# A change to a kernel

A Trainium2 kernel in Tile for eight cores. Each change is traced through the code before it is run; then its result is given, and at the end why.

## The inputs

From the reference program:

~~~python
D_MODEL = 1024
BATCH = 1
SEQ = 512
DEPTH = 2
HEAD_DIM = 64
BLK = 128
GRID_W = 64
WIN_HEADS = 4
WIN_KV_HEADS = 2
WINDOW = 128
MLA_HEADS = 4
MLA_Q_RANK = 256
MLA_KV_RANK = 128
MLA_NOPE = 64
MLA_ROPE = 32
MLA_V = 64
AX_HEADS = 4
AX_KV_HEADS = 2
DIFF_HEADS = 4
DIFF_QK = 32
DIFF_V = 64
A_COLS = (WIN_HEADS + 2 * WIN_KV_HEADS) * HEAD_DIM
B_COLS = MLA_Q_RANK + MLA_KV_RANK + MLA_ROPE
C_COLS = (AX_HEADS + 2 * AX_KV_HEADS) * HEAD_DIM
D_COLS = DIFF_HEADS * (4 * DIFF_QK + DIFF_V)
N_IN = A_COLS + B_COLS + C_COLS + D_COLS
D_MIX = WIN_HEADS * HEAD_DIM + MLA_HEADS * MLA_V + AX_HEADS * HEAD_DIM + DIFF_HEADS * DIFF_V
D_FF = 2816
ROPE_BASE = 10000.0
NORM_EPS = 1e-5
NEG_INF = -1e30
kernel_name = "hybrid_parallel_heads_deepnorm_encoder"
_drawn_inputs = setup_float32
def setup_float32(seed: int = 0) -> dict:
    key = jax.random.key(0)
    ks = jax.random.split(key, 20)
    f32 = jnp.float32
    beta = (8 * DEPTH) ** -0.25
    def nrm(k, shape, scale):
        return jax.random.normal(k, shape, f32) * scale
    return {
        "x": nrm(ks[0], (BATCH, SEQ, D_MODEL), 1.0),
        "w_in": nrm(ks[1], (DEPTH, D_MODEL, N_IN), D_MODEL ** -0.5),
        "win_sink": nrm(ks[2], (DEPTH, WIN_HEADS), 0.5),
        "mla_q_norm": 1.0 + nrm(ks[3], (DEPTH, MLA_Q_RANK), 0.02),
        "mla_w_uq": nrm(ks[4], (DEPTH, MLA_Q_RANK, MLA_HEADS * (MLA_NOPE + MLA_ROPE)), MLA_Q_RANK ** -0.5),
        "mla_kv_norm": 1.0 + nrm(ks[5], (DEPTH, MLA_KV_RANK), 0.02),
        "mla_w_ukv": nrm(ks[6], (DEPTH, MLA_KV_RANK, MLA_HEADS * (MLA_NOPE + MLA_V)), MLA_KV_RANK ** -0.5),
        "ax_q_norm": 1.0 + nrm(ks[7], (DEPTH, HEAD_DIM), 0.02),
        "ax_k_norm": 1.0 + nrm(ks[8], (DEPTH, HEAD_DIM), 0.02),
        "diff_lambda": nrm(ks[9], (DEPTH, 4, DIFF_QK), 0.1),
        "diff_subln": 1.0 + nrm(ks[10], (DEPTH, DIFF_V), 0.02),
        "w_out": nrm(ks[11], (DEPTH, D_MIX, D_MODEL), beta * D_MIX ** -0.5),
        "ffn_w_gu": nrm(ks[12], (DEPTH, 2, D_MODEL, 2 * D_FF), D_MODEL ** -0.5),
        "ffn_w_down": nrm(ks[13], (DEPTH, 2, D_FF, D_MODEL), beta * D_FF ** -0.5),
        "ln_g": 1.0 + nrm(ks[14], (DEPTH, 3, D_MODEL), 0.02),
        "ln_b": nrm(ks[15], (DEPTH, 3, D_MODEL), 0.02),
    }
def setup_float32(seed=0):
    import zlib
    import numpy as np
    out = dict(_drawn_inputs(seed))
    spreads = {}
    factors = {'win_sink': 8.0,
     'mla_q_norm': 8.0,
     'mla_kv_norm': 8.0,
     'ax_q_norm': 8.0,
     'ax_k_norm': 8.0,
     'diff_lambda': 4.214,
     'diff_subln': 8.0}
    for name, (base, spread) in spreads.items():
        noise = np.random.default_rng([zlib.crc32(name.encode()), seed]).standard_normal(out[name].shape)
        drawn = base * np.exp(spread * noise) if base else spread * noise
        out[name] = __import__('jax').numpy.asarray(drawn.astype(out[name].dtype))
    for name, factor in factors.items():
        out[name] = (out[name] * factor).astype(out[name].dtype)
    return out
def setup_inputs():
    return {k: jnp.asarray(v).astype(jnp.bfloat16) for k, v in setup_float32(0).items()}
~~~

## The kernel

This version passes the check below. Parts that the changes do not touch are left out, as marked.

~~~python
import math
import ml_dtypes
import numpy as np
import concourse.bass as bass
from concourse import mybir
F32 = mybir.dt.float32
F16 = mybir.dt.float16
BF16 = mybir.dt.bfloat16
ACT = mybir.ActivationFunctionType
OP = mybir.AluOpType
AX = mybir.AxisListType
NCORE = 8
GROUPS = [list(range(NCORE))]
S = 512
D = 1024
DFF = 2816
FF = DFF // NCORE
OWN = S // NCORE
NCH = 2
CT = OWN // NCH
CN = CT * NCORE
KT = D // 128
# ... lines 23 to 34 left out
def _host_tables():
# ... lines 36 to 49 left out
    for r in range(NCORE):
        sl = slice(r * OWN, (r + 1) * OWN)
# ... lines 52 to 73 left out
    cb = np.zeros((128, 9, 128), np.float32)
# ... lines 75 to 84 left out
    cb[0, 8] = 1.0
# ... lines 86 to 92 left out
class Kern:
# ... lines 94 to 96 left out
        self.const = es(tc.sbuf_pool(name="const", bufs=1))
# ... lines 98 to 102 left out
    def pbig(self):
        return self.big.tile([128, 512], F32, name="pb", tag="pb")
# ... lines 105 to 112 left out
    def exchange(self, dst, src, **kw):
        with self.tc.collective(replica_groups=GROUPS, shared_outs=[dst], sems=1) as cc:
            inc = cc.remote_dma_broadcast_einops(dst, src, remote_sem=cc.sems[0], **kw)
            cc.wait_inc(cc.sems[0], inc, acquire=[dst])
    def constants_a(self):
        nc = self.nc
        self.tabs = _host_tables()
        self.idb = self.const.tile([128, 128], BF16, name="idb")
# ... lines 121 to 123 left out
    def constants_b(self):
        nc, ins = self.nc, self.ins
        dist_a, dist_d, rope, sel, c16, cb = self.tabs
# ... lines 127 to 130 left out
        self.cb = self.const.tile([128, 9, 128], BF16, name="cb")
        self.c16 = self.const.tile([128, 7, 128], F16, name="c16")
        self.tab_a = self.const.tile([64, 512], BF16, name="tab_a")
        self.tab_d = self.const.tile([64, 512], F16, name="tab_d")
        self.rope = self.const.tile([128, 4, OWN], F32, name="rope")
        self.sel = self.const.tile([128, 4, 2, 96], F16, name="sel")
        self.vec = vec = self.const.tile([128, 128], BF16, name="vec")
        self.row = row = self.const.tile([1, 264], BF16, name="row")
# ... lines 139 to 149 left out
        load(self.cb[:].rearrange("p a b -> p (a b)"), nc.inline_tensor(cb, name="tab_cb")[:, :])
# ... lines 151 to 153 left out
        load(self.tab_d[:], nc.inline_tensor(dist_d, name="tab_dd")[bass.ds(pid * OWN, OWN), :])
        load(self.sel[:].rearrange("p a b c -> p (a b c)"), nc.inline_tensor(sel, name="tab_sel")[:, :])
        self.ident = self.c16[:, 0, :]
        self.ident_half = self.c16[:, 1, :]
        self.stack = self.c16[:, 2, 0:64]
        self.epsb = self.const.tile([128, 1], F32, name="epsb")
        nc.vector.memset(self.epsb[:], EPS)
# ... lines 161 to 168 stand in the diff
        nc.vector.tensor_copy(vb[:], pv[:])
        vt = self.const.tile([128, 128], F32, name="vt")
        nc.vector.tensor_copy(vt[:], vb[:])
        self.vt = vt
        pr = self.psmall()
        nc.tensor.matmul(pr[:, 0:4], self.cb[:, 5, :], vb[:, 102:106], start=True, stop=True)
        vr = self.const.tile([128, 4], F32, name="vr")
        nc.vector.tensor_copy(vr[:], pr[:, 0:4])
        self.axt = []
        for l in range(2):
            a = self.const.tile([128, 4, OWN], F32, name=f"axt{l}")
            for j in range(2):
# ... lines 181 to 183 left out
                nc.vector.tensor_scalar(a[:, 2 * j, :], self.rope[:, 2, :], gc, sc, OP.mult, OP.mult)
                nc.vector.tensor_scalar(a[:, 2 * j + 1, :], self.rope[:, 3, :], gr, sc, OP.mult, OP.mult)
            self.axt.append(a)
        pb = self.psmall()
        nc.tensor.matmul(pb[:, 0:264], self.cb[0:1, 8, :], row[:], start=True, stop=True)
        bc = self.const.tile([128, 264], F32, name="bc")
        nc.vector.tensor_copy(bc[:], pb[:, 0:264])
        sink = self.const.tile([128, 2], F32, name="sink")
# ... lines 192 to 194 left out
        nsink = self.const.tile([128, 2], F32, name="nsink")
        nc.vector.tensor_scalar(nsink[:], sink[:], -1.0, None, OP.mult)
        self.sink, self.nsink = sink, nsink
        lp = bc[:, 8:264].rearrange("p (l a b d) -> p l a b d", l=2, a=2, b=2)
        pr_ = self.const.tile([128, 2, 2, 32], F32, name="lamprod")
        nc.vector.tensor_tensor(pr_[:], lp[:, :, :, 0, :], lp[:, :, :, 1, :], OP.mult)
        ls = self.const.tile([128, 2, 2], F32, name="lamsum")
        nc.vector.tensor_reduce(out=ls[:], in_=pr_[:], axis=AX.X, op=OP.add)
        le = self.const.tile([128, 2, 2], F32, name="lamexp")
        nc.scalar.activation(le[:], ls[:], ACT.Exp)
        lamv = self.const.tile([128, 2], F32, name="lamv")
        sub = self.const.tile([128, 2], F32, name="sublng")
# ... lines 207 to 214 left out
    def evac_on(self, which, out, in_):
        if which:
            self.nc.scalar.copy(out, in_)
        else:
            self.nc.vector.tensor_copy(out, in_)
# ... lines 220 to 275 left out
    def prep_small(self, l, w):
# ... lines 277 to 289 left out
        uv = self.wp.tile([128, 256], BF16, name=f"uv{l}", tag="uv")
# ... lines 291 to 300 left out
    def warm(self, n):
        ps = self.psmall()
        for _ in range(n):
            self.nc.tensor.matmul(ps[:], self.zero[:, 0:128], self.zero[:], start=True, stop=True)
    def prep_rot(self, l, w):
        nc = self.nc
        rot = self.rot
        sv = w["in"][:, :, 896:1312].rearrange("p k (a h e) -> p k a h e", h=2, e=16)
        dv = rot[:, :, 32:448].rearrange("p k (a h e) -> p k a h e", h=2, e=16)
        for k in range(KT):
            for h in range(2):
                nc.vector.tensor_copy(dv[:, k, :, h, :], sv[:, k, :, 1 - h, :])
        nc.vector.tensor_copy(rot[:, :, 0:32], w["in"][:, :, 896:928])
        w["rot"] = rot
# ... lines 315 to 318 left out
    def start_x2(self):
        nc = self.nc
        self.X = self.new_x()
# ... lines 322 to 324 left out
        xs = []
# ... lines 326 to 331 left out
    def new_xs(self, c):
        return self.act.tile([128, KT, CT], F16, name="xs", tag=f"xs{c}", bufs=1)
    def gather_x(self, c, xs):
        xg = self.act.tile([128, NCORE, KT * CT], F16, name="xg", tag=f"xg{c}", bufs=1)
        self.exchange(xg[:], xs[:].rearrange("p k t -> p (k t)"), repeat="R p f -> S p R f")
        return xg
    def new_x(self):
        return [self.act.tile([128, KT, CT], F32, name="X", tag=f"X{c}") for c in range(NCH)]
    def gu(self, xg, W, h, m):
        nc = self.nc
        m0, mn = FFM[m]
        xv = xg[:].rearrange("p r (k t) -> p r k t", k=KT)
# ... lines 344 to 350 left out
        sl = self.act.tile([128, CN], F32, name="sl", tag="sl")
# ... lines 352 to 355 left out
    def down(self, W, h, ys, mps):
        nc = self.nc
        for mp in mps:
            pd = self.pbig()
            for mm in range(2):
                m = 2 * mp + mm
                for kk, (k0, kn) in enumerate(FFM):
                    nc.tensor.matmul(pd[:, mm * CN:(mm + 1) * CN], W[1][0:kn, kk, m * 128:(m + 1) * 128], h[0:kn, kk, :],
                                     start=(kk == 0), stop=(kk == 2))
            self.evac_on(mp % 2, ys[:, :, 2 * mp:2 * mp + 2, :].rearrange("p s m t -> p m s t"),
                         pd[:].rearrange("p (m s t) -> p m s t", m=2, s=NCORE))
    def scatter(self, ys):
        rv = self.act.tile([128, NCORE, KT * CT], F16, name="rv", tag="rv")
        self.exchange(rv[:], ys[:].rearrange("p s m t -> p s (m t)"), rearrange="R p S f -> S p R f")
        return rv
    def red(self, rv, c):
        p = self.psmall()
        for r in range(NCORE):
            self.nc.tensor.matmul(p[:, 0:KT * CT], self.ident_half, rv[:, r, :], start=(r == 0), stop=(r == NCORE - 1))
        return self.ln_begin(p[:, 0:KT * CT].rearrange("p (k t) -> p k t", k=KT), c)
    def ln_begin(self, y, c):
        nc, T = self.nc, CT
        z = self.act.tile([128, KT, T], F32, name="z", tag="z")
        nc.vector.scalar_tensor_tensor(z[:], self.X[c][:], ALPHA, y, OP.mult, OP.add)
        sb = self.act.tile([128, 2, KT, T], BF16, name="sb", tag="sb")
        nc.scalar.activation(sb[:, 1], z[:], ACT.Square)
        nc.vector.tensor_copy(sb[:, 0], z[:])
        return z, sb
    def ln_stats(self, st):
        nc, T = self.nc, CT
        z, sb = st
        ps = self.psmall()
        for k in range(KT):
            nc.tensor.matmul(ps[:, 0:2 * T], self.cb[:, 1, :], sb[:, :, k, :], start=(k == 0), stop=(k == KT - 1))
        return z, ps
    def ln_fin(self, st, c, l, i, Xn, out16, xl=None):
        nc, T = self.nc, CT
        z, ps = st
        sv = self.act.tile([128, 3, T], F32, name="st", tag="st")
        bt = lambda a: a.unsqueeze(1).to_broadcast([128, KT, T])
        li = (l * 3 + i) * KT
        bg = lambda o: self.vt[:, o + li:o + li + KT].unsqueeze(2).to_broadcast([128, KT, T])
        nc.scalar.activation(sv[:, 0, :], ps[:, 0:T], ACT.Square)
        zc = self.act.tile([128, KT, T], F32, name="zc", tag="zc")
        nc.vector.tensor_tensor(zc[:], z[:], bt(ps[:, 0:T]), OP.subtract)
        nc.vector.tensor_tensor(sv[:, 1, :], ps[:, T:2 * T], sv[:, 0, :], OP.subtract)
        self.rsqrt(sv[:, 2, :], sv[:, 1, :])
        nc.vector.tensor_tensor(zc[:], zc[:], bg(0), OP.mult)
# ... lines 404 to 416 stand in the diff
        ys = [self.act.tile([128, NCORE, KT, CT], F16, name="ys", tag="ys") for _ in range(2)]
# ... lines 418 to 423 stand in the diff
        self.pump(next(pm), self.gu(xg[1], W, h[1], 0))
        self.down(W, h[0], ys[0], range(4))
        rv0 = self.scatter(ys[0])
        if mid is not None:
            mid()
        self.pump(next(pm), self.gu(xg[1], W, h[1], 1))
# ... lines 430 to 451 stand in the diff
        pQ = [None, None]
        B = {}
        def proj(p, slot, c, c0, w_, lo, o=None):
            n = KT * (2 if lo else 1)
            i = 0
            o = slot * T + c * CT if o is None else o
            for part in ((xh, xl) if lo else (xh,)):
                for k in range(KT):
                    nc.tensor.matmul(p[:, o:o + CT], w_[:, k, c0:c0 + 128], part[c][:, k, :],
                                     start=(i == 0), stop=(i == n - 1))
                    i += 1
# ... lines 463 to 470 stand in the diff
            for slot, c0 in enumerate((0, 128, 1440, 1568)):
                proj(pQ[c], slot, c, c0, win, False, slot * CT)
        def proj_q2(c):
            for slot, c0, ww, lo in ((4, 512, win, True), (5, 640, win, True), (6, 928, win, False), (7, 1056, win, False),
                                     (8, 64, rot, False), (9, 192, rot, False)):
                proj(pQ[c], slot, c, c0, ww, lo, slot * CT)
# ... lines 477 to 479 left out
        sq_ = lambda c, a, b: pQ[c][:, a * CT:b * CT]
        def scaled(n, out, in_, sc):
            nc.scalar.mul(out, in_, sc)
        def q_ad(c):
            n = 0
            for g in range(2):
                ps_ = slice(64 * g, 64 * g + 64)
                for i in range(2):
                    scaled(n, QA[c][ps_, g, i, :], pQ[c][64 * i:64 * i + 64, g * CT:(g + 1) * CT], 0.125)
                    n += 1
            for hh in range(2):
                for m in range(2):
                    ps_ = slice(64 * hh + 32 * m, 64 * hh + 32 * m + 32)
# ... lines 493 to 500 stand in the diff
            B["sqq", c], B["cqs", c] = sqq, cqs
        def q_sq2(c):
            cqs = B["cqs", c]
            for k in range(2):
                g_ = self.vt[:, 96 + 2 * l + k:97 + 2 * l + k]
                nc.vector.scalar_tensor_tensor(cqs[:, 1, k, :], sq_(c, 4 + k, 5 + k), g_, cqs[:, 0, k, :], OP.mult, OP.subtract)
        def q_stats(c):
            sqq = B["sqq", c]
            ps = self.psmall()
            for k in range(2):
                nc.tensor.matmul(ps[:, 0:CT], self.cf[:, 0, :], sqq[:, k, :], start=(k == 0), stop=(k == 1))
            nc.tensor.matmul(ps[:, CT:3 * CT], self.cf[:, 2, :], sqq[:, 2:4, :], start=True, stop=True)
            rq = m1.tile([128, 3, CT], F32, name="rq", tag=f"rq{c}")
            self.rsqrt(rq[:].rearrange("p a t -> p (a t)"), ps[:, 0:3 * CT])
            B["rq", c] = rq
        def q_axial(c):
            c1 = m1.tile([128, 2, CT], F32, name="c1", tag=f"c1{c}")
            c2 = m1.tile([128, 2, CT], F32, name="c2", tag=f"c2{c}")
            b2 = lambda a: a[:, C[c]].unsqueeze(1).to_broadcast([128, 2, CT])
            v2 = lambda a: a.rearrange("p (i t) -> p i t", i=2)
            nc.vector.tensor_tensor(c1[:], v2(sq_(c, 6, 8)), b2(axt[:, 0, :]), OP.mult)
            nc.vector.tensor_tensor(c2[:], v2(sq_(c, 8, 10)), b2(axt[:, 1, :]), OP.mult)
            nc.vector.tensor_tensor(c1[:], c1[:], c2[:], OP.add)
            B["c1", c] = c1
        def q_axial2(c):
            c1, rq = B["c1", c], B["rq", c]
            for g in range(2):
                ps_ = slice(64 * g, 64 * g + 64)
                for i in range(2):
                    pi = slice(64 * i, 64 * i + 64)
                    nc.vector.tensor_tensor(QC[c][ps_, g, i, :], c1[pi, g, :], rq[pi, 1 + g, :], OP.mult)
        def q_up(c):
            cqs = B["cqs", c]
            pU = self.psmall()
            for slot in range(4):
                n = 0
                for part in range(2):
                    for k in range(2):
                        nc.tensor.matmul(pU[:, slot * CT:(slot + 1) * CT], w["uqr"][:, k, slot, :], cqs[:, part, k, :],
                                         start=(n == 0), stop=(n == 3))
                        n += 1
            B["pU", c] = pU
        def q_up2(c):
            rq, pU = B["rq", c], B["pU", c]
            scB = 96.0 ** -0.5
            qn = m1.tile([128, 2, CT], F32, name="qn", tag=f"qn{c}")
            nc.vector.scalar_tensor_tensor(qn[:], pU[:, 0:2 * CT].rearrange("p (a t) -> p a t", a=2), scB,
                                           rq[:, 0:1, :].to_broadcast([128, 2, CT]), OP.mult, OP.mult)
            qr = m1.tile([128, 3, CT], F32, name="qr", tag=f"qr{c}")
            nc.vector.tensor_tensor(qr[:, 0, :], pU[:, 2 * CT:3 * CT], self.rope[:, 0, C[c]], OP.mult)
            nc.vector.tensor_tensor(qr[:, 1, :], pU[:, 3 * CT:4 * CT], self.rope[:, 1, C[c]], OP.mult)
            nc.vector.tensor_tensor(qr[:, 0, :], qr[:, 0, :], qr[:, 1, :], OP.add)
            nc.vector.scalar_tensor_tensor(qr[:, 2, :], qr[:, 0, :], scB, rq[:, 0, :], OP.mult, OP.mult)
            B["qn", c], B["qr", c] = qn, qr
        def q_split(c):
            qn, qr = B["qn", c], B["qr", c]
            for i in range(2):
                ps_ = slice(64 * i, 64 * i + 64)
                nc.scalar.copy(QN[c][ps_, 0, :, i, :], qn[ps_])
            qrs = m1.tile([128, 2, CT], F16, name="qrs", tag=f"qrs{c}")
            nc.scalar.copy(qrs[:, 0, :], qr[:, 2, :])
            B["qrs", c] = qrs
        def q_split2(c):
            qn, qr, qrs = B["qn", c], B["qr", c], B["qrs", c]
            for i in range(2):
                ps_ = slice(64 * i, 64 * i + 64)
                nc.vector.tensor_tensor(QN[c][ps_, 1, :, i, :], qn[ps_], QN[c][ps_, 0, :, i, :], OP.subtract)
            nc.vector.tensor_tensor(qrs[:, 1, :], qr[:, 2, :], qrs[:, 0, :], OP.subtract)
        def q_absorb(c):
            pA = self.psmall()
            for hp in range(2):
                for part in range(2):
                    nc.tensor.matmul(pA[:, hp * 64:(hp + 1) * 64], w["ukt"][:, hp, :],
                                     QN[c][:, part, hp, :, :], start=(part == 0), stop=(part == 1))
            qrs = B["qrs", c]
            for h in range(4):
# ... lines 577 to 625 stand in the diff
        rk = m1.tile([128, 2, T], F32, name="rk")
        self.rsqrt(rk[:].rearrange("p a t -> p (a t)"), ps[:, 0:2 * T])
        ck = m1.tile([128, T], F32, name="ck")
        kr = m1.tile([32, 3, T], F32, name="kr")
        nc.vector.tensor_tensor(kr[:, 0, :], pB[0:32, T:2 * T], self.rope[0:32, 0, :], OP.mult)
        nc.vector.tensor_tensor(kr[:, 1, :], pB[32:64, T:2 * T], self.rope[32:64, 1, :], OP.mult)
        nc.vector.tensor_tensor(kr[:, 2, :], kr[:, 0, :], kr[:, 1, :], OP.add)
        cc = m1.tile([128, 2, T], F32, name="ckc")
        nc.vector.tensor_tensor(cc[:, 0, :], sl(pB, 3), axt[:, 2, :], OP.mult)
        nc.vector.tensor_tensor(cc[:, 1, :], sl(pB, 4), axt[:, 3, :], OP.mult)
        nc.vector.tensor_tensor(cc[:, 0, :], cc[:, 0, :], cc[:, 1, :], OP.add)
        nc.vector.scalar_tensor_tensor(ck[:], sl(pB, 0), self.vt[:, 100 + l:101 + l], rk[:, 0, :], OP.mult, OP.mult)
        nc.scalar.copy(KS2[:, 1, :], ck[:])
        nc.scalar.copy(KS2[0:32, 3, :], kr[:, 2, :])
        nc.scalar.copy(KS2[32:64, 3, :], kr[:, 2, :])
        nc.vector.tensor_tensor(KS2[:, 0, :], cc[:, 0, :], rk[:, 1, :], OP.mult)
        nc.vector.tensor_tensor(KS2[:, 2, :], ck[:], KS2[:, 1, :], OP.subtract)
        krl = m1.tile([32, T], F16, name="krl")
        nc.vector.tensor_tensor(krl[:], kr[:, 2, :], KS2[0:32, 3, :], OP.subtract)
        nc.vector.tensor_copy(KS2[64:96, 3, :], krl[:])
        KA2 = m1.tile([128, NCORE, 4 * T], F16, name="KA2")
# ... lines 647 to 676 stand in the diff
                nc.tensor.matmul(s[:], lt, rh, start=(n == 0), stop=(n == len(mms) - 1))
            return s
        def softmax(s, sink=False):
            nm = self.act.tile([128, 4], F32, name="nm", tag="nm", bufs=4)
            nc.vector.tensor_reduce(out=nm[:, 0:1], in_=s[:], axis=AX.X, op=OP.max, negate=True)
            if sink:
                nc.vector.tensor_tensor(nm[:, 0:1], nm[:, 0:1], self.nsink[:, l:l + 1], OP.min)
            p = self.act.tile([128, 512], F16, name="p", tag="p", bufs=4)
            ex = nc.scalar.activation(p[:], s[:], ACT.Exp, bias=nm[:, 0:1], accum_out=nm[:, 1:2])
            self.pump(next(pm), ex)
# ... lines 687 to 689 left out
        def diag(rl):
            dg = self.act.tile([128, 128], F16, name="dg", tag="dg", bufs=3)
            nc.vector.tensor_scalar(dg[:], self.ident, rl, None, OP.mult)
            return dg
        def S(kind, c, t=0):
            fl = lambda a: a.rearrange("p a b q -> p (a b q)")
            if kind == "A":
                s = scores([(fl(QA[c][:]), kv1[:, 0]), (self.cb[0:64, 6 + c, :], self.tab_a[:])])
            elif kind == "D":
                s = scores([(fl(QD[c][:, t]), kv1[:, 1 + t]), (self.c16[0:64, 3 + 2 * c + t, :], self.tab_d[:])])
            elif kind == "C":
                s = scores([(fl(QC[c][:]), kv2[:, 0])])
            else:
                QB, QBr = B["QB", c], B["QBr", c]
                s = scores([(QB[:, 0], kv2[:, 1]), (QB[:, 0], kv2[:, 2]), (QB[:, 1], kv2[:, 1]),
                            (QBr[:], kv2[0:96, 3])])
            B[kind, c, t] = s
        def M(kind, c, t=0):
            B[kind, c, t] = softmax(B[kind, c, t], kind == "A")
        def G(kind, c, t=0):
            p, nm = B[kind, c, t]
            if kind == "A":
                nc.vector.tensor_tensor(nm[:, 1:2], nm[:, 1:2], nm[:, 3:4], OP.add)
            nc.vector.reciprocal(nm[:, 2:3], nm[:, 1:2])
            rl = nm[:, 2:3]
            if kind == "D":
                dg = self.act.tile([128, 64], F16, name="dgd", tag="dgd", bufs=3)
                nc.vector.tensor_scalar(dg[:], self.stack, rl, self.lamv[:, l:l + 1], OP.mult, OP.mult)
            else:
                dg = diag(rl)
            B[kind, c, t] = (p, dg)
        def P(kind, c, e):
# ... lines 722 to 728 left out
            else:
                p, dg = B[kind, c, 0]
                for j in range(4):
                    nc.tensor.matmul(pt[:, j * 128:(j + 1) * 128], p[:, j * 128:(j + 1) * 128], dg[:], start=True, stop=True)
            PT = self.act.tile([128, 512], F16, name="PT", tag="PT", bufs=3)
            self.evac_on(e, PT[:], pt[:])
            B[kind, c, "PT"] = PT
        def O(kind, c):
            PT = B[kind, c, "PT"]
            o = self.psmall()
            if kind in "AC":
                vc, k0 = (0, 0) if kind == "A" else (128, 4)
                for j in range(4):
                    nc.tensor.matmul(o[:, 0:128], VA[:, j, vc:vc + 128], PT[:, j * 128:(j + 1) * 128], start=(j == 0), stop=(j == 3))
                for g in range(2):
                    ps_ = slice(64 * g, 64 * g + 64)
                    self.evac_on(0, OT[c][ps_, k0:k0 + 2, :], o[ps_, g * 64:g * 64 + 64].rearrange("p (i t) -> p i t", i=2))
                return
            for t in range(2):
                for j in range(4):
                    if kind == "D":
                        lt, rh = VA[:, j, 256 + 128 * t:384 + 128 * t], PT[:, t * 256 + j * 64:t * 256 + j * 64 + 64]
                    else:
                        lt, rh = B["VB"][:, j, t * 128:t * 128 + 128], PT[:, j * 128 + t * 64:j * 128 + t * 64 + 64]
                    nc.tensor.matmul(o[:, t * 64:t * 64 + 64], lt, rh, start=(j == 0), stop=(j == 3))
            ov = o[:, 0:128].rearrange("p (t i q) -> p t i q", t=2, i=2)
            for i in range(2):
                ps_ = slice(64 * i, 64 * i + 64)
                dst = OD[c][ps_, :, :] if kind == "D" else OT[c][ps_, 2:4, :]
                self.evac_on(0, dst, ov[ps_, :, i, :])
            if kind == "D":
                B["od", c] = True
                sqd = m1.tile([128, 2, CT], BF16, name="sqd", tag=f"sqd{c}")
                nc.scalar.activation(sqd[:], OD[c][:], ACT.Square)
                B["sqd", c] = sqd
        def subln(c):
            ps = self.psmall()
            nc.tensor.matmul(ps[:, 0:2 * CT], self.cb[:, 4, :], B["sqd", c][:], start=True, stop=True)
            rd = m1.tile([128, 2, CT], F32, name="rd", tag=f"rd{c}")
            self.rsqrt(rd[:].rearrange("p a t -> p (a t)"), ps[:, 0:2 * CT])
            B["rd", c] = rd
# ... lines 770 to 785 stand in the diff
                for k in range(8):
# ... lines 787 to 826 stand in the diff
                f()
            for f in qact.get(n, ()):
                f()
        st1 = self.ln_stats(wout(1))
        self.ln_fin(st1, 1, l, 1, Xn, xs[1][:])
        xg1 = self.gather_x(1, xs[1])
        self.X = Xn
        return [xg0, xg1]
    def store(self, c, xb):
        nc = self.nc
        on = self.act.tile([CT, D], BF16, name="on", tag=f"on{c}", bufs=1)
        pt = self.big.tile([CT, D], BF16, name="pto", tag="pb")
        for k in range(KT):
            nc.tensor.transpose(pt[:, k * 128:(k + 1) * 128], xb[:, k, :], self.ident_b)
        for e in range(2):
            self.evac_on(e, on[:, e * 512:(e + 1) * 512], pt[:, e * 512:(e + 1) * 512])
        og = self.wp.tile([CT, NCORE, D], BF16, name="og", tag=("wo", "gu0")[c])
        self.exchange(og[:], on[:], repeat="R p f -> S p R f")
        o = self.out[0].rearrange("(r c p) n -> c p r n", r=NCORE, c=NCH)
        nc.sync.dma_start(out=o[c], in_=og[:])
    def run(self, es):
        nc = self.nc
        self.queue = []
        self.zero = self.const.tile([128, 512], BF16, name="zero")
        nc.vector.memset(self.zero[:], 0.0)
        self.W = {}
# ... lines 853 to 855 left out
        self.W[0, 0] = self.load_ffn(0, 0)
        self.pump(4)
        xs = self.start_x2()
        self.constants_b()
        self.pump(9)
        self.m1 = es(self.tc.sbuf_pool(name="mix", bufs=1))
        self.rot = self.wp.tile([128, KT, 512], BF16, name="rot")
        mk = lambda n, shape: [self.const.tile([128] + shape, F16, name=f"{n}{c}") for c in range(2)]
# ... lines 864 to 867 left out
        self.KS2 = self.const.tile([128, 4, OWN], F16, name="KS2")
        nc.vector.memset(self.KS2[96:128, 3, :], 0.0)
        for t in self.QN + self.QA + self.QC + self.QD:
            nc.vector.memset(t[:], 0.0)
        nc.vector.memset(self.rot[:, :, 448:512], 0.0)
        ET = mybir.EngineType
        with self.tc.manual_schedule(engines={ET.PE, ET.Activation, ET.DVE}):
            self.warm(10)
            self.body(xs)
# ... lines 877 to 905 stand in the diff
    from contextlib import ExitStack
    with ExitStack() as stack:
        k = Kern(tc, ins, outs, stack.enter_context)
        k.run(stack.enter_context)
~~~

## The check

Each version is built for the chip and then run in the instruction-level simulator with its race detector on. The run must end, and the outputs must be finite and agree with the reference within bounds. A version can fail by a data race, a semaphore race, a deadlock, NaN or inf, wrong values, a read of memory that it has not written, or a refusal by the build. The simulator fills memory that was never written with NaN and refuses most reads of bytes that still belong to an earlier tile. Tile gives a tile its slot at its first write; tiles of one tag take their slots in the order in which the code first writes them, while other ready work may be reordered; a deadlock over slots is found when the kernel is built. The race detector takes semaphore waits and drains, with what follows from them, as order. Queue order serves between TensorE's matmuls and transposes, except in the row-tile case below; on another engine it does not order a compute instruction's write after an earlier compute instruction's read, whatever the distance. It also counts as data races, when nothing orders them, two engines on one PSUM bank and 32-partition quadrant, reads included; two matmuls from different row tiles of one tiling mode into one bank and quadrant; and two Pool instructions in which different Q7 cores both read or both write the same 16 partitions, the cores being counted from each operand's start partition. A wait on an engine's compute instruction covers its earlier compute instructions. Most reads of SBUF or PSUM bytes last written under another tensor's name are refused, padding included.

## Change 1, to the kernel above

~~~diff
--- before.py
+++ after.py
@@ -161,8 +161,8 @@
     def constants_c(self):
         nc, ins = self.nc, self.ins
         vec, row = self.vec, self.row
-        self.cf = self.const.tile([128, 3, 128], F32, name="cf")
-        nc.vector.tensor_copy(self.cf[:], self.cb[:, 2:5, :])
+        self.cf = self.const.tile([128, 3, 128], F16, name="cf")
+        nc.vector.tensor_scalar(self.cf[:], self.cb[:, 2:5, :], 256.0, None, OP.mult)
         pv = self.small.tile([128, 128], BF16, name="pv", tag="ps")
         nc.tensor.transpose(pv[:], vec[:], self.ident_b)
         vb = self.const.tile([128, 128], BF16, name="vb")
@@ -404,13 +404,14 @@
         nc.vector.tensor_tensor(zc[:], zc[:], bt(sv[:, 2, :]), OP.mult)
         nc.vector.tensor_tensor(out16, zc[:], bg(48), OP.add)
         if Xn is not None:
+            Xn[c] = self.act.tile([128, KT, CT], F32, name="X", tag=f"X{c}")
             nc.vector.tensor_tensor(Xn[c][:], zc[:], bg(48), OP.add)
         if xl is not None:
             nc.vector.tensor_tensor(xl, Xn[c][:], out16, OP.subtract)
     def rsqrt(self, y, v):
         self.nc.scalar.activation(y, v, ACT.Ln, bias=self.epsb[:, 0:1])
         self.nc.scalar.activation(y, y, ACT.Exp, scale=-0.5)
-    def ffn_phase(self, l, i, xg, pumps, mid=None):
+    def ffn_phase(self, l, i, xg, pumps, first, mid=None, between=None):
         nc = self.nc
         W = self.W[l, i]
         h = [self.act.tile([128, 3, CN], F16, name="h", tag="h") for _ in range(2)]
@@ -418,6 +419,8 @@
         pm = iter(pumps)
         for m in range(3):
             mk = self.gu(xg[0], W, h[0], m)
+            if between is not None:
+                between(m)
             self.pump(next(pm), self.gu_first if (l, i) == (0, 0) else mk)
         if (l, i) == (0, 0):
             self.constants_c()
@@ -430,22 +433,25 @@
         self.pump(next(pm), self.gu(xg[1], W, h[1], 2))
         self.ln_tables()
         st = self.red(rv0, 0)
-        self.down(W, h[1], ys[1], range(2))
-        st = self.ln_stats(st)
-        self.down(W, h[1], ys[1], range(2, 4))
-        rv1 = self.scatter(ys[1])
-        return st, rv1
+        self.down(W, h[1], ys[1], range(1))
+        first(self.ln_stats(st))
+        self.down(W, h[1], ys[1], range(1, 4))
+        return self.scatter(ys[1])
     def mid(self, l, w):
         self.prep_small(l, w)
+        if l:
+            self.prep_rot(l, w)
+    def new_xh(self):
+        m1 = self.m1
+        return ([m1.tile([128, KT, CT], F16, name="xh", tag=f"xh{c}") for c in range(2)],
+                [m1.tile([128, KT, CT], F16, name="xl", tag=f"xl{c}") for c in range(2)])
     def ln_tables(self):
         self.nc.scalar.preload_act_table_set("natural_log_exp_and_others")
-    def mixers(self, l, w, st, rv1, Xn):
+    def mixers(self, l, w, rv1, Xn, xh, xl):
         nc = self.nc
         T = OWN
         m1 = self.m1
         win = w["in"]
-        xh = [m1.tile([128, KT, CT], F16, name="xh", tag=f"xh{c}") for c in range(2)]
-        xl = [m1.tile([128, KT, CT], F16, name="xl", tag=f"xl{c}") for c in range(2)]
         xv = m1.tile([128, KT, T], F16, name="xv")
         C = [slice(0, CT), slice(CT, 2 * CT)]
         pK, pB = self.pbig(), self.pbig()
@@ -463,8 +469,9 @@
         def proj_k1(c):
             for slot, c0 in enumerate((256, 1696, 1824)):
                 proj(pK, slot, c, c0, win, False)
-        def proj_k2(c):
-            for slot, c0, ww, lo in ((0, 768, win, True), (3, 1184, win, False), (4, 320, rot, False), (1, 0, rot, True)):
+        def proj_k2(c, which=range(4)):
+            ks = ((0, 768, win, True), (3, 1184, win, False), (4, 320, rot, False), (1, 0, rot, True))
+            for slot, c0, ww, lo in (ks[i] for i in which):
                 proj(pB, slot, c, c0, ww, lo)
         def proj_q1(c):
             pQ[c] = self.pbig()
@@ -493,8 +500,8 @@
                     scaled(n, QD[c][ps_, :, hh, m, :], pQ[c][ps_, 2 * CT:4 * CT].rearrange("p (t q) -> p t q", t=2), scD)
                     n += 1
         def q_sq(c):
-            sqq = m1.tile([128, 4, CT], F32, name="sqq", tag=f"sqq{c}")
-            nc.scalar.activation(sqq[:].rearrange("p a t -> p (a t)"), sq_(c, 4, 8), ACT.Square)
+            sqq = m1.tile([128, 4, CT], F16, name="sqq", tag=f"sqq{c}")
+            nc.scalar.activation(sqq[:].rearrange("p a t -> p (a t)"), sq_(c, 4, 8), ACT.Square, scale=1.0 / 16)
             cqs = m1.tile([128, 2, 2, CT], F16, name="cqs", tag=f"cqs{c}")
             for k in range(2):
                 nc.scalar.mul(cqs[:, 0, k, :], sq_(c, 4 + k, 5 + k), self.vt[:, 96 + 2 * l + k:97 + 2 * l + k])
@@ -577,49 +584,48 @@
                 for part in range(2):
                     nc.tensor.matmul(pA[0:96, 128 + h * CT:128 + (h + 1) * CT], self.sel[:, h, part, :], qrs[:, part, :],
                                      start=(part == 0), stop=(part == 1))
+            B["pA", c] = pA
+        def q_absorb1(c):
+            pA = B["pA", c]
             QB = m1.tile([128, 2, 128], F16, name="QB", tag=f"QB{c}")
             nc.scalar.copy(QB[:, 0, :], pA[:, 0:128])
             QBr = m1.tile([96, 128], F16, name="QBr", tag=f"QBr{c}")
             nc.scalar.copy(QBr[:], pA[0:96, 128:256])
-            B["QB", c], B["QBr", c], B["pA", c] = QB, QBr, pA
+            B["QB", c], B["QBr", c] = QB, QBr
         def q_absorb2(c):
             QB = B["QB", c]
             nc.vector.tensor_tensor(QB[:, 1, :], B["pA", c][:, 0:128], QB[:, 0, :], OP.subtract)
-        self.ln_fin(st, 0, l, 0, Xn, xh[0][:], xl[0][:])
-        self.prep_rot(l, w)
+        if l == 0:
+            self.prep_rot(l, w)
         rot = w["rot"]
         proj_k1(0)
+        st = self.red(rv1, 1)
         proj_q1(0)
-        st = self.red(rv1, 1)
-        proj_k2(0)
+        proj_k2(0, (0, 1))
         st = self.ln_stats(st)
+        proj_k2(0, (2, 3))
         proj_q2(0)
         self.ln_fin(st, 1, l, 0, Xn, xh[1][:], xl[1][:])
         self.X = Xn
         q_sq(0)
         for c in range(2):
             nc.gpsimd.tensor_copy(xv[:, :, C[c]], xh[c][:])
+        q_sq2(0)
+        q_stats(0)
         proj_k1(1)
         sl = lambda p, a, b=None: p[:, a * T:(b or a + 1) * T]
         KS1 = m1.tile([128, 3, T], F16, name="KS1")
         KS2 = self.KS2
         VS = m1.tile([64, 512], F16, name="VS")
-        sqk = m1.tile([128, 2, T], F32, name="sqk")
+        sqk = m1.tile([128, 2, T], F16, name="sqk")
         nc.scalar.copy(KS1[:].rearrange("p a t -> p (a t)"), sl(pK, 0, 3))
         KA1 = m1.tile([128, NCORE, 3 * T], F16, name="KA1")
         self.exchange(KA1[:], KS1[:].rearrange("p a t -> p (a t)"), repeat="R p f -> S p R f")
-        q_sq2(0)
-        q_stats(0)
-        q_ad(0)
         proj_k2(1)
+        nc.scalar.activation(sqk[:, 0, :], sl(pB, 0), ACT.Square, scale=1.0 / 16)
+        nc.scalar.activation(sqk[:, 1, :], sl(pB, 3), ACT.Square, scale=1.0 / 16)
+        q_up(0)
         self.prep_ukt(w)
-        nc.scalar.activation(sqk[:, 0, :], sl(pB, 0), ACT.Square)
-        nc.scalar.activation(sqk[:, 1, :], sl(pB, 3), ACT.Square)
-        q_up(0)
-        q_axial(0)
-        q_up2(0)
-        q_split(0)
-        proj_q1(1)
         ps = self.psmall()
         nc.tensor.matmul(ps[:, 0:T], self.cf[:, 1, :], sqk[:, 0, :], start=True, stop=True)
         nc.tensor.matmul(ps[:, T:2 * T], self.cf[:, 2, :], sqk[:, 1, :], start=True, stop=True)
@@ -647,30 +653,14 @@
         self.exchange(KA2[:], KS2[:].rearrange("p a t -> p (a t)"), repeat="R p f -> S p R f")
         kv1 = KA1[:].rearrange("p r (a j e) -> p a j r e", a=3, j=4)
         kv2 = KA2[:].rearrange("p r (a j e) -> p a j r e", a=4, j=4)
-        proj_q2(1)
-        q_ad(1)
-        q_sq(1)
-        q_axial2(0)
-        q_split2(0)
-        q_sq2(1)
-        q_axial(1)
-        pV = self.pbig()
-        for c0, n, o in ((384, 128, 0), (1952, 256, 256), (1312, 128, 128)):
-            for k in range(KT):
-                nc.tensor.matmul(pV[0:64, o:o + n], xv[:, k, :], win[:, k, c0:c0 + n], start=(k == 0), stop=(k == KT - 1))
-        q_stats(1)
-        q_absorb(0)
-        q_up(1)
-        nc.vector.tensor_copy(VS[:], pV[0:64, :])
-        VA = m1.tile([128, 4, 512], F16, name="VA")
-        self.exchange(VA[:], VS[:], repeat="R (j p) c -> S (R p) j c", sizes={"j": 4, "p": 16})
         wo = self.load_out(l)
         self.W[l, 1] = self.load_ffn(l, 1)
         if l == 0:
             self.W[1, 0] = self.load_ffn(1, 0)
+        VA = m1.tile([128, 4, 512], F16, name="VA")
         OT = [m1.tile([128, 8, CT], F16, name="OT", tag=f"OT{c}") for c in range(2)]
         OD = [m1.tile([128, 2, CT], F32, name="OD", tag=f"OD{c}") for c in range(2)]
-        pm = iter((2, 2, 2, 1, 1, 1, 1, 1, 1, 1))
+        pm = iter((2, 2, 2, 2, 2, 2, 2, 1, 1, 1))
         def scores(mms):
             s = self.pbig()
             for n, (lt, rh) in enumerate(mms):
@@ -770,16 +760,19 @@
         def subln2(c):
             rd = B["rd", c]
             nc.vector.scalar_tensor_tensor(OT[c][:, 6:8, :], OD[c][:], self.sub[:, l:l + 1], rd[:], OP.mult, OP.mult)
-        def v_b():
-            VB = m1.tile([128, 4, 256], F16, name="VB")
+        def v_ch():
             CH = m1.tile([128, 4, NCORE, 16], F16, name="CH")
-            nc.vector.tensor_copy(CH[:], kv2[:, 1])
+            nc.gpsimd.tensor_copy(CH[:], kv2[:, 1])
+            B["VB"] = m1.tile([128, 4, 256], F16, name="VB")
+            B["CH"] = CH
+        def v_mm():
             for jj in range(2):
                 pv = self.pbig()
                 for j in range(2):
-                    nc.tensor.matmul(pv[:, j * 256:(j + 1) * 256], CH[:, 2 * jj + j].rearrange("p r e -> p (r e)"), w["uv"][:], start=True, stop=True)
-                self.evac_on(jj, VB[:, 2 * jj:2 * jj + 2, :].rearrange("p a b -> p (a b)"), pv[:])
-            B["VB"] = VB
+                    nc.tensor.matmul(pv[:, j * 256:(j + 1) * 256], B["CH"][:, 2 * jj + j].rearrange("p r e -> p (r e)"), w["uv"][:], start=True, stop=True)
+                B["pv", jj] = pv
+        def v_ev(jj):
+            self.evac_on(jj, B["VB"][:, 2 * jj:2 * jj + 2, :].rearrange("p a b -> p (a b)"), B["pv", jj][:])
         def wout(c):
             po = self.psmall()
             for m in range(KT):
@@ -787,40 +780,64 @@
                     nc.tensor.matmul(po[:, m * CT:(m + 1) * CT], wo[:, k, m * 128:(m + 1) * 128], OT[c][:, k, :],
                                      start=(k == 0), stop=(k == 7))
             return self.ln_begin(po[:, 0:KT * CT].rearrange("p (m t) -> p m t", m=KT), c)
+        proj_q1(1)
+        proj_q2(1)
+        q_ad(0)
+        q_axial(0)
+        q_up2(0)
+        q_split(0)
+        S("A", 0)
+        S("D", 0, 0)
+        q_ad(1)
+        q_sq(1)
+        q_axial2(0)
+        q_split2(0)
+        M("A", 0)
+        q_sq2(1)
+        pV = self.pbig()
+        for c0, n, o in ((384, 128, 0), (1952, 256, 256), (1312, 128, 128)):
+            for k in range(KT):
+                nc.tensor.matmul(pV[0:64, o:o + n], xv[:, k, :], win[:, k, c0:c0 + n], start=(k == 0), stop=(k == KT - 1))
+        q_stats(1)
+        q_absorb(0)
+        q_up(1)
+        M("D", 0, 0)
+        nc.vector.tensor_copy(VS[:], pV[0:64, :])
+        q_axial(1)
+        self.exchange(VA[:], VS[:], repeat="R (j p) c -> S (R p) j c", sizes={"j": 4, "p": 16})
         tiles = [("A", 0, 0), ("D", 0, 0), ("D", 0, 1), ("C", 0, 0), ("B", 0, 0),
                  ("D", 1, 0), ("D", 1, 1), ("C", 1, 0), ("A", 1, 0), ("B", 1, 0)]
         N = len(tiles)
         F = lambda f, c: (lambda: f(c))
+        q_absorb1(0)
         q_absorb2(0)
+        v_ch()
         W_ = lambda n: (lambda: self.warm(n))
-        qdve = {0: [F(q_up2, 1)], 1: [F(q_axial2, 1)], 3: [F(q_split2, 1)],
-                5: [F(q_absorb2, 1)], 7: [F(subln2, 0)], 11: [F(subln2, 1)]}
-        qact = {1: [F(q_split, 1)]}
-        qpe = {0: [W_(4)], 1: [W_(2)], 3: [v_b], 4: [F(q_absorb, 1)], 6: [F(subln, 0)], 10: [F(subln, 1)]}
+        qdve = {0: [F(q_up2, 1)], 1: [F(q_axial2, 1)], 3: [F(q_split2, 1), F(v_ev, 0)],
+                6: [F(q_absorb2, 1)], 7: [F(subln2, 0)], 11: [F(subln2, 1)]}
+        qact = {1: [F(q_split, 1)], 3: [F(v_ev, 1)], 5: [F(q_absorb1, 1)]}
+        qpe = {0: [W_(3)], 1: [W_(2)], 2: [v_mm], 4: [F(q_absorb, 1)], 6: [F(subln, 0)], 10: [F(subln, 1)]}
         first = lambda tile: tile[0] == "D" and tile[2] == 0
-        S(*tiles[0])
         for n in range(N + 3):
-            if n + 1 < N:
+            if n == 8:
+                st0 = wout(0)
+            if 1 <= n and n + 1 < N:
                 S(*tiles[n + 1])
-            if n < N:
+            if 2 <= n < N:
                 M(*tiles[n])
             if n >= 3 and not first(tiles[n - 3]):
                 O(*tiles[n - 3][:2])
             for f in qdve.get(n, ()):
                 f()
-            if n == 8:
-                st0 = wout(0)
             if n == 9:
                 st0 = self.ln_stats(st0)
-                Xn = self.new_x()
+                Xn = [None, None]
                 xs = [self.new_xs(c) for c in range(2)]
-            if 1 <= n <= N and n != 10:
+            if 1 <= n <= N:
                 G(*tiles[n - 1])
             if n == 9:
                 self.ln_fin(st0, 0, l, 1, Xn, xs[0][:])
                 xg0 = self.gather_x(0, xs[0])
-            if n == 10:
-                G(*tiles[n - 1])
             if 2 <= n < N + 2 and not first(tiles[n - 2]):
                 P(tiles[n - 2][0], tiles[n - 2][1], n < 9 or n % 2)
             for f in qpe.get(n, ()):
@@ -877,29 +894,41 @@
     def body(self, xs):
         xg = [self.gather_x(c, xs[c]) for c in range(2)]
         w = self.load_in(0)
+        between = None
         for l in range(2):
-            st, rv1 = self.ffn_phase(l, 0, xg, (99, 0, 0, 0, 0, 0) if l == 0 else (2, 2, 1, 0, 99, 0),
-                                     mid=lambda: self.mid(l, w))
-            xg = self.mixers(l, w, st, rv1, self.new_x())
+            xh, xl = self.new_xh()
+            Xn = [None, None]
+            rv1 = self.ffn_phase(l, 0, xg, (99, 0, 0, 0, 0, 0) if l == 0 else (2, 2, 99, 0, 0, 0),
+                                 lambda st: self.ln_fin(st, 0, l, 0, Xn, xh[0][:], xl[0][:]),
+                                 mid=lambda: self.mid(l, w), between=between)
+            xg = self.mixers(l, w, rv1, Xn, xh, xl)
             if l == 0:
                 w = self.load_in(1)
-            st, rv1 = self.ffn_phase(l, 1, xg, (2, 2, 2, 0, 2, 1))
-            if l == 0:
-                Xn = self.new_x()
-                xs = [self.new_xs(c) for c in range(2)]
-                self.ln_fin(st, 0, l, 2, Xn, xs[0][:])
-                xg0 = self.gather_x(0, xs[0])
-                self.warm(10)
-                st = self.ln_stats(self.red(rv1, 1))
-                self.ln_fin(st, 1, l, 2, Xn, xs[1][:])
-                xg = [xg0, self.gather_x(1, xs[1])]
-                self.X = Xn
+                Xf = [None, None]
+                xs = [None, None]
+                xg2 = [None, None]
+                def first(st):
+                    xs[0] = self.new_xs(0)
+                    self.ln_fin(st, 0, 0, 2, Xf, xs[0][:])
+                    xg2[0] = self.gather_x(0, xs[0])
+                rv1 = self.ffn_phase(l, 1, xg, (2, 2, 2, 0, 2, 2), first)
+                stB = [None]
+                def between(m, rv1=rv1):
+                    if m == 0:
+                        stB[0] = self.red(rv1, 1)
+                    elif m == 1:
+                        stB[0] = self.ln_stats(stB[0])
+                        xs[1] = self.new_xs(1)
+                        self.ln_fin(stB[0], 1, 0, 2, Xf, xs[1][:])
+                        xg2[1] = self.gather_x(1, xs[1])
+                        self.X = Xf
+                xg, nbetween = xg2, between
             else:
                 xb = [self.act.tile([128, KT, CT], BF16, name="xb", tag="xb") for _ in range(2)]
-                self.ln_fin(st, 0, l, 2, None, xb[0][:])
-                st = self.red(rv1, 1)
+                rv1 = self.ffn_phase(l, 1, xg, (99, 0, 0, 0, 0, 0),
+                                     lambda st: self.ln_fin(st, 0, 1, 2, None, xb[0][:]))
                 self.store(0, xb[0])
-                st = self.ln_stats(st)
+                st = self.ln_stats(self.red(rv1, 1))
                 self.ln_fin(st, 1, l, 2, None, xb[1][:])
                 self.store(1, xb[1])
 def kernel(tc, ins, outs):
~~~

### Trace

1. Hunks in order.
   - `cf` becomes F16 and holds `cb[:, 2:5]` times 256.
   - `ln_fin` allocates `Xn[c]` itself (tags X0, X1).
   - `ffn_phase` gains `first` and `between` and returns only the scatter. Its `down` splits into 1 and 3.
   - `mid` runs `prep_rot` for layer 1. `new_xh` is hoisted out of `mixers`.
   - `proj_k2` takes a subset of slots.
   - `sqq` and `sqk` become F16 with input scale 1/16.
   - `q_absorb` splits off `q_absorb1`.
   - The projection, score and softmax order moves. `v_b` splits into `v_ch`, `v_mm` and `v_ev`, with the CH copy on Pool.
   - The pump counts, the loop tables and `body` change.

2. Do the two scales cancel? Square with `scale=1.0 / 16` gives x²/256, and `cf` carries 256 times the averaging matrix. `q_stats` reads `cf[:, 0]` and `cf[:, 2]` with `sqq`. The key statistics read `cf[:, 1]` and `cf[:, 2]` with `sqk`. Every printed reader of `cf` meets a scaled square. `subln` uses `self.cb[:, 4, :]` with the BF16 `sqd`, so it stays unscaled on both sides. If the planes hold 1/256, 1/128 and 1/64 (those lines are left out), the products are 1, 2 and 4, exact in F16. Projections near 1 give squares near 0.004. F16 subnormal steps of 6e-8, times 256, are about 1.5e-5 in x², which is small against a mean near 1. Both matmul operands are F16, so the types agree.

3. Does `ln_fin` read an X before it exists? `Xn[c] = self.act.tile(...)` precedes the write, and `xl` reads `Xn[c]` after it. The old X[0] is read by `ln_begin` inside `red(rv0, 0)`, earlier on DVE than the new write. In `mixers`, `red(rv1, 1)` reads `self.X[1]` before `self.X = Xn`. `wout(0)` and `wout(1)` read `self.X`, the first list. The name `Xn` is rebound at n=9 but `self.X` is not until the end.

4. Is `between` the right function, with its inputs ready? For l=0, `between = None`. The `def between(m, rv1=rv1)` binds the scatter of phase (0,1). At l=1, m=0 calls `red(rv1, 1)` with `self.X[1]` from `mixers`. At m=1 come `ln_stats`, `ln_fin` into `Xf[1]`, the gather into `xg2[1]` and `self.X = Xf`. `xg` is the same list as `xg2`. `gu(xg[0])` uses the gather made by `first`, and `gu(xg[1], W, h[1], 0)` comes after the m loop, when `xg2[1]` is filled. `red(rv0, 0)` then reads `Xf[0]`, set in `first`.

5. Do the early gathers land on live data? `xg0` has one buffer. In phase (0,1), all three `gu(xg[0], ...)` precede `first`, so its readers do not stand behind the new write on PE. `xg1` is rewritten in the next phase, after `gu(xg[1], W, h[1], 2)` of (0,1). The collective that writes a peer's buffer is the same `exchange`, with `acquire=[dst]`. No cycle appears.

6. Can Ln and Exp amid the `gu` activations read the wrong table? The Trainium skill, on ScalarE activation LUTs, warns that a missing function gives garbage, and says a back-end pass puts a load before each activation that needs one. The added switches cost time only.

7. Is the layer-1 weight read before its load is issued? `mid` now reads `w["in"]` in `prep_rot`. The pumps `(2, 2, 99, 0, 0, 0)` reach 99 at m=2, before `mid()`. `rot` is then rewritten; its layer-0 readers, `proj_q2(1)` included, are earlier on PE. For l=0, `prep_rot` stands in `mixers` before `proj_k1(0)`, with 99 pumped first. In `mixers` the pump iterator has ten entries; `M` runs twice early and for n=2..9, which is ten. `wout(0)` at n=8 follows eight pumps totalling 15, against 12 before it earlier, so `wo` is not issued later than before.

8. Do the `pb` banks close a cycle? Their count is in left-out lines. First writes run pK, pQ0, pB, pQ1, sA, sD, pV. pQ1 lives until `q_axial(1)`, which follows the VS copy on DVE. sD needs its Exp, behind the `q_stats(1)` rsqrt on ACT, which needs a PE matmul after pV. So pQ1, sD and pV must coexist: three banks. The passing kernel writes pK, pQ0 and pB before the KS1 copy that frees pK, so three exist. At n=2, `v_mm` makes two tiles. At n=3, S("B",0) writes before `v_ev(0)`, which sits on DVE behind the O("A",0) evacuation, itself behind S("B",0) on PE. sC's Exp needs nothing later on PE. pv0, pv1 and sB are again three at most, since pv1 is evacuated on ACT independently.

9. Do the `ps` banks? pU0 is held from `q_up(0)` until `q_up2(0)`, across `prep_ukt` (body left out) and the key statistics. The key-statistics tile frees by rsqrt without pU0, so two suffice for the printed lines. Then come the `q_stats(1)` tile, pA0 and pU1. pA0 frees through `q_absorb1(0)` and `q_absorb2(0)`, which need M("D",0,0) and VS, not pU1. pA1 is held from n=4 to n=6 beside each O tile: two. `ln_stats` at n=9 holds one until `ln_fin` in the same trip.

10. Trips of the loop. At n=0 there is no S or M, only `q_up2(1)` and the warm matmuls. At n=1, S("D",0,1), G("A"), `q_axial2(1)` and `q_split(1)`, whose `qn` is from n=0. At n=3, S("B",0) reads QB and QBr, written by `q_absorb1(0)` and `q_absorb2(0)` before the loop. At n=7, O("B",0) reads VB, both halves written at n=3. At n=8, `wout(0)` reads OT[0]: `subln2(0)` and O("B",0) are at n=7. S("B",1) at n=8 follows `q_absorb2(1)` at n=6. At n=12 the last O runs, then `wout(1)`. The `p` tag has four buffers: at M("B",0), D00, D01, C0 and B0 are live, and A was freed by P at n=2.

11. Is the CH copy legal on Pool? KA2 and CH are both SBUF, so the GpSimd ban on PSUM is not touched. Both operands start at partition 0, so each Q7 core keeps its own sixteen partitions. CH is written in full before `v_mm` reads it, and VB by `v_ev` before O. Tile orders these cross-engine edges.

12. Does splitting `proj_k2(0)` harm accumulation in pB? Slots 0 and 3, then 4 and 1, each run start to stop before the next. `start` clears bits only, leaving finished columns, and `ln_stats` writes another tile's bank.

13. Is the tail sound? `store(0, xb[0])` follows `first`, which filled `xb[0]`; `red(rv1, 1)` then reads `self.X[1]`, the second `mixers` list. Space shrinks with `cf`, `sqq` and `sqk`.

14. Nothing found is certain or even likely on the printed lines. The residual risk is slot pressure in the unseen bank counts and in `prep_ukt`. The riskiest new access is `gu` on `xg2[1]`, closed by `xg2[1] = self.gather_x(1, xs[1])` at m=1. The forecast is a pass.

Verdict before the run: it passes the check (chance of passing: 77 in 100).

### Result

The version passed the check.

## Why change 1 passed

A near version read memory that it had not written, or went out of bounds:

~~~text
concourse.bass_interp.WorkerFailure: Worker process crashed during simulation: 1 (exit code 1), 2 (exit code 1), 3 (exit code 1), 4 (exit code 1), 5 (exit code 1), 6 (exit code 1), 7 (exit code 1), 8 (exit code 1)
Worker 1 raised RuntimeError: Attempt to read data for sbuf tensor X_1931 (id: 209) accessed memory that's potentially conflicting with
- X_1492 (line 339, id: 164)
~~~

From that version to this one:

~~~diff
--- before.py
+++ after.py
@@ -405,4 +405,5 @@
         nc.vector.tensor_tensor(out16, zc[:], bg(48), OP.add)
         if Xn is not None:
+            Xn[c] = self.act.tile([128, KT, CT], F32, name="X", tag=f"X{c}")
             nc.vector.tensor_tensor(Xn[c][:], zc[:], bg(48), OP.add)
         if xl is not None:
@@ -831,5 +832,5 @@
             if n == 9:
                 st0 = self.ln_stats(st0)
-                Xn = self.new_x()
+                Xn = [None, None]
                 xs = [self.new_xs(c) for c in range(2)]
             if 1 <= n <= N:
@@ -897,5 +898,5 @@
         for l in range(2):
             xh, xl = self.new_xh()
-            Xn = self.new_x()
+            Xn = [None, None]
             rv1 = self.ffn_phase(l, 0, xg, (99, 0, 0, 0, 0, 0) if l == 0 else (2, 2, 99, 0, 0, 0),
                                  lambda st: self.ln_fin(st, 0, l, 0, Xn, xh[0][:], xl[0][:]),
@@ -904,21 +905,23 @@
             if l == 0:
                 w = self.load_in(1)
-                Xn = self.new_x()
-                xs = [self.new_xs(c) for c in range(2)]
+                Xf = [None, None]
+                xs = [None, None]
                 xg2 = [None, None]
                 def first(st):
-                    self.ln_fin(st, 0, 0, 2, Xn, xs[0][:])
+                    xs[0] = self.new_xs(0)
+                    self.ln_fin(st, 0, 0, 2, Xf, xs[0][:])
                     xg2[0] = self.gather_x(0, xs[0])
                 rv1 = self.ffn_phase(l, 1, xg, (2, 2, 2, 0, 2, 2), first)
-                st = [None]
-                def between(m):
+                stB = [None]
+                def between(m, rv1=rv1):
                     if m == 0:
-                        st[0] = self.red(rv1, 1)
+                        stB[0] = self.red(rv1, 1)
                     elif m == 1:
-                        st[0] = self.ln_stats(st[0])
-                        self.ln_fin(st[0], 1, 0, 2, Xn, xs[1][:])
+                        stB[0] = self.ln_stats(stB[0])
+                        xs[1] = self.new_xs(1)
+                        self.ln_fin(stB[0], 1, 0, 2, Xf, xs[1][:])
                         xg2[1] = self.gather_x(1, xs[1])
-                        self.X = Xn
-                xg = xg2
+                        self.X = Xf
+                xg, nbetween = xg2, between
             else:
                 xb = [self.act.tile([128, KT, CT], BF16, name="xb", tag="xb") for _ in range(2)]
~~~

The easiest break was `between`. It is defined while l is 0 but runs inside the first l=1 call of `ffn_phase`, and Python looks up a closure's names when it runs.

In the near version it used `Xn`, which the loop had by then rebound with `Xn = self.new_x()`. At m=1 it would write the finished layer into element 1 of the new list and set `self.X = Xn`. Element 0 of that list had no write yet, since `first` had filled the older list's element 0. `red(rv0, 0)` then reads `self.X[0]`, before the `first` of that phase writes it. The message does not give the line of that read, but it fits: a read of `X_1931` at bytes last held by another X tile, `X_1492`. The pairing of names is likely, not shown.

In this version `first` and `between` both use `Xf`, which only the l=0 branch assigns, so rebinding `Xn` at l=1 cannot reach it. `self.X = Xf` hands on a list with both elements written. The deciding rule is Python's closure lookup, seen in the code; the message shows the check on stale bytes. The default `rv1=rv1` was not needed for this call, because `rv1` is reassigned only after `ffn_phase` returns.

On a chip. No chip run of this version is shown, and a pass in the simulator leaves that open.

The trace in hindsight. The forecast was right. Step 4 decided it: it follows `between` into l=1 and ends with `red(rv0, 0)` reading `Xf[0]`, "set in `first`". It did not ask whether the closure's list name is rebound in the loop, the very point on which the near version failed, and step 14 named `xg2[1]` as the riskiest access instead. Recounted: ten pumps, and 15 against 12 before `wout(0)`. Steps 8 and 9 rested on left-out bank counts, `prep_ukt` and part of `P`; step 2 on unseen planes of `cb`. The pass settles those slot doubts for the build and the numeric one for these inputs.

To carry over. When a change defers work in a closure that runs in a later loop trip, check each captured name for rebinding before the call, and that every element of the list it installs has been written.
